# A change to a kernel

A Trainium2 kernel in raw Bass. Each change is traced through the code before it is run; then its result is given, and at the end why.

## The inputs

From the reference program:

~~~python
D_MODEL = 1024
BATCH = 1
SEQ = 256
DEPTH = 2
N_MIXERS = 2
D_PLE = 256
D_FF = 2816
RMS_EPS = 1e-6
SSD_EXPAND = 2
SSD_D_INNER = SSD_EXPAND * D_MODEL
SSD_HEAD_DIM = 64
SSD_HEADS = SSD_D_INNER // SSD_HEAD_DIM
SSD_GROUPS = 8
SSD_D_STATE = 128
SSD_CONV = 5
SSD_CHUNK = 128
SSD_BC = SSD_GROUPS * SSD_D_STATE
SSD_CONV_DIM = SSD_D_INNER + 4 * SSD_BC
SSD_IN_DIM = SSD_D_INNER + SSD_CONV_DIM + 2 * SSD_HEADS
GRID_W = 64
NA_HEAD_DIM = 64
NA_HEADS = D_MODEL // NA_HEAD_DIM
NA_WIN_ROWS = 8
NA_WIN_COLS = 16
NA_QBLOCK_COLS = 16
NA_KBLOCK_COLS = NA_QBLOCK_COLS + NA_WIN_COLS
NA_RPB_ROWS = 2 * NA_WIN_ROWS - 1
NA_RPB_COLS = 2 * NA_WIN_COLS - 1
N_SSD_LAYERS = (DEPTH + 1) // 2
N_NA_LAYERS = DEPTH // 2
DEPTH_2 = 1
HEAD_DIM = 64
N_HEADS_SB = 8
N_HEADS_FOX = 8
N_HEADS_MOBA = 8
BRANCH_WIDTH = 8 * HEAD_DIM
N_BRANCH = 3
D_FF_2 = 4 * D_MODEL
Q_BLOCK = 128
MOBA_BLOCK = 256
MOBA_TOPK = 3
MOBA_Q_CHUNK = 32
NEG_INF = -1e30
FORGET_BIAS_INIT = 2.0
def setup_inputs(seed=0):
    out = dict(first_inputs(seed))
    for name, value in second_inputs(seed + 1).items():
        if name != "x":
            out[name + "_2"] = value
    return out
def setup_inputs(seed=0):
    import zlib
    import numpy as np
    out = dict(_drawn_inputs(seed))
    spreads = {}
    factors = {'ffn1_norm': 4.668,
     'ffn2_norm': 7.13,
     'ple_norm': 27.648,
     'ple_post_norm': 21.557,
     'ssd_d': 7.285,
     'ssd_norm': 4.05,
     'na_q_norm': 24.889,
     'na_k_norm': 28.426,
     'na_rpb': 64.0,
     'norm_mix_2': 7.272,
     'norm_mlp_2': 17.704,
     'norm_final_2': 7.432,
     'b_forget_2': 2.8}
    for name, (base, spread) in spreads.items():
        noise = np.random.default_rng([zlib.crc32(name.encode()), seed]).standard_normal(out[name].shape)
        drawn = base * np.exp(spread * noise) if base else spread * noise
        out[name] = __import__('jax').numpy.asarray(drawn.astype(out[name].dtype))
    for name, factor in factors.items():
        out[name] = (out[name] * factor).astype(out[name].dtype)
    return out
~~~

## The kernel

This version passes the check below. Parts that the changes do not touch are left out, as marked.

~~~python
# ... lines 1 to 3 stand in the diff
from concourse import mybir
F32 = mybir.dt.float32
F32R = mybir.dt.float32r
ALU = mybir.AluOpType
ACT = mybir.ActivationFunctionType
AX = mybir.AxisListType.X
P = 128
D = 1024
EPS = 1e-6
BIG = 1e30
# ... lines 14 to 20 stand in the diff
C_CM = C_REL + 384
C_NA = C_CM + 128
# ... lines 23 to 58 left out
GROUPS = {
    "t_sums": "cum cumT dtm fcum fgm", "t_scores": "nscore tscore", "t_turned": "npT tturn xT", "t_values": "values tval",
    "a_gates": "aexp dtabs dtexp dtln lnd ct fabs fexp fln", "a_exp": "nexp texp sexp", "a_turned": "pt s2",
    "a_softplus": "spabs spexp spln", "a_split": "oThi oShi mixhi m_hi pThi", "a_nonlinear": "relu ftmp sig psig",
    "v_gates": "fgT dtT zs dt dta dtadd dtpos nml later fgadd lsg cq yms qgain pms", "v_max": "nmax tmax", "v_recip": "nrec trec",
# ... lines 64 to 70 stand in the diff
    def __init__(self, sems, known):
        self.sems, self.known = sems, known
        self.noted, self.count = {}, {}
    def sig(self, name, *key, by=1):
        sem = SEMAPHORE.get(name, name)
        self.count[sem] = self.count.get(sem, 0) + by
        self.noted[(name,) + key] = self.count[sem]
        return self.sems[sem], by
    def at(self, name, *key):
        return SEMAPHORE.get(name, name), self.known[(name,) + key] if self.known else 0
class Lane:
    def __init__(self, e, sems):
        self.e, self.sems, self.met, self.n, self.ready = e, sems, {}, 0, 0
    def wait_ge(self, name, value):
        if self.met.get(name, 0) < value:
            self.e.wait_ge(self.sems[name], value)
            self.met[name] = value
# ... lines 88 to 92 left out
class Names:
    def __init__(self, make):
        self.make, self.held = make, {}
    def __getitem__(self, name):
        if name not in self.held:
            self.held[name] = self.make(name)
        return self.held[name]
def f(x):
    return x.bitcast(F32)
def flat(x):
    return x.rearrange("p a b -> p (a b)")
def wsrc(w, k0, nk, c0, nc_):
# ... lines 105 to 118 stand in the diff
        for c in range(11):
            if extra is not None and c in (0, 2):
                p.add(("pproj", extra, c // 2), [wsrc(dr["ple_w_proj"][extra], 0, 2, c * 256, 512)], 2, 512)
# ... lines 122 to 138 stand in the diff
                p.add(("pgate", i, c, k), [wsrc(dr["ple_w_gate"][i], 4 * k, 4, c * 512, 512)], 4, 512)
    ffn(0, dr["ffn1_w_gu"][0], dr["ffn1_w_down"][0])
    w = dr["ssd_w_in"][0]
    p.add(("dt",), [wsrc(w, 0, 8, 8192, 64)], 8, 64)
    for label in SSD_TILES:
        if label[0] == "bc":
            base = 4096 + 2048 * label[2] + label[1] * P
            p.add(label, [wsrc(w, 0, 8, base, P), wsrc(w, 0, 8, base + 1024, P)], 8, 256)
# ... lines 147 to 176 left out
    for c in range(8):
        for k in range(2):
            p.add(("mup", c, k), [wsrc(dr["w_up_2"][0], 4 * k, 4, c * 512, 512)], 4, 512)
    for c in range(2):
        for y in range(8):
            p.add(("mdown", c, y), [wsrc(dr["w_down_2"][0], 4 * y, 4, c * 512, 512)], 4, 512)
    return p
SSD_TILES = [label for g in range(7) for label in (("z", g), ("x", g), ("bc", g, 0), ("bc", g, 1))]
# ... lines 185 to 191 stand in the diff
QUARTERS = ((0, 0), (0, 1), (1, 0), (1, 1))
QK_COL = (0, 1536, 3080)
GCOL = [PR_N, PR_N + 8, PR_N + 16, PR_N + 24, PR_N + 32, PR_N + 40, PR_N + 48, PR_N + 56, PR_MIX2, PR_MLP2]
def part(label, t, c, nco=2):
    return ("w_rel",) + label if t == 1 and c == nco - 1 else ("part",) + label + (t, c)
class Rot:
    def __init__(self, *ids):
        self.ids, self.i, self.held = ids, 0, set()
    def take(self):
        while True:
            b = self.ids[self.i % len(self.ids)]
            self.i += 1
            if b not in self.held:
                self.held.add(b)
                return b
# ... lines 207 to 213 left out
    for what, x in uses:
# ... lines 215 to 249 left out
    for what, m in three_steps():
# ... lines 251 to 268 left out
        elif what in ("logs", "sums"):
# ... lines 270 to 273 left out
def half(label, t):
    return (("w_rel",) if t else ("half",)) + label
def pair(c):
# ... lines 277 to 286 left out
def programs(dr, mem, banks, plan, ev):
    sig, at = ev.sig, ev.at
# ... lines 289 to 294 left out
    ss, ms, rs = st[:, 0:4], st[:, 4:6], st[:, 6:8]
    tile = plan.index
# ... lines 297 to 318 stand in the diff
        return st[:, 33 + 2 * (r % 2) + t:34 + 2 * (r % 2) + t]
    rsb = hwb[:, 0:256]
# ... lines 321 to 336 left out
    def named(label):
        return ("w_rel",) + label
# ... lines 339 to 356 left out
    def slot(label, j):
# ... lines 358 to 360 left out
    def block(label, j):
        return 2 * label[1] + j if label[0] == "x" else 16 + 16 * label[2] + 8 * j + label[1]
# ... lines 363 to 377 left out
    def itself(g, t):
        F0, B1, _, _ = weights(g)
# ... lines 380 to 382 left out
    def across(g, d):
        F0, B1, _, _ = weights(g)
        return B1[:, :, 0:P] if d else F0[:, :, P:256]
    def before_weights(g):
        if g == len(PREP) + 1:
            return ("w_rel",) + SSD_TILES[-1]
# ... lines 389 to 392 left out
    def sync(S):
        e = S.e
# ... lines 395 to 412 stand in the diff
                S.wait_ge(*at("y", 7))
            e.dma_start(mem["pT"][:, :, :], dr["pT"][i]).then_inc(*sig("d_pt", i, by=16))
# ... lines 415 to 421 stand in the diff
        def begin(n, i):
            ks = OPENING[n][i]
            k, z = ks[0], ks[-1] + 1
            slot = wview("raw", n)
            for c, src in enumerate(plan.tiles[n][0]):
                e.dma_start(slot[:, k:z, 256 * c:256 * c + 256], src[:, k:z, :]).then_inc(*sig(f"d_k{n}{i}", by=16))
        def residual(t, c):
            e.dma_start(h[:, t, chunk(c)], xsrc[:, t, chunk(c)]).then_inc(*sig(f"d_x{t}{c}", by=16))
# ... lines 430 to 432 left out
        residual(0, 1)
        residual(1, 1)
# ... lines 435 to 441 stand in the diff
                table()
# ... lines 443 to 445 left out
        for t in range(2):
            for c in range(2):
                S.wait_ge(*at("out", t, c))
                e.dma_start(outd[:, t, chunk(c)], xn[:, t, chunk(c)]).then_inc(*sig("d_out", t, c, by=16))
        S.wait_ge(*at("d_out", 1, 1))
        e.nop()
    def tensor(T):
# ... lines 453 to 461 left out
        def take(*label):
            n = T.n
            T.n += 1
            if tile[label] != n:
                raise ValueError(label)
            T.wait_ge(*at("w_hi", n))
            T.wait_ge(*at("w_lo", n))
            return wview("whi", n), wview("wlo", n)
        def featmajor(out, hi, lo, j, rhi, rlo, nk=8):
            for k in range(nk):
                mm(out, hi[:, k, j:j + P], rhi[:, k, :], k == 0, False)
                mm(out, hi[:, k, j:j + P], rlo[:, k, :], False, False)
                last = mm(out, lo[:, k, j:j + P], rhi[:, k, :], False, k == nk - 1)
            return last
        def tokmajor(outs, hi, lo, xhi, xlo, k0, nk, first, final, xw=None):
            for k in range(nk):
                for t in range(2):
# ... lines 479 to 489 left out
                    for o, z in cols:
                        last = mm(o, xl, hi[:, k, z], False, final and k == nk - 1)
# ... lines 492 to 501 left out
        def token_block(la, lb, bs, xhi, xlo, xw=None, between=None):
# ... lines 503 to 506 left out
        def token_half(x, label, bs, xhi, xlo, xw=None):
# ... lines 508 to 510 left out
            for t in range(2):
                for k in range(4):
# ... lines 513 to 520 left out
                    last = mm(banks[bs[t]], xl, hi[:, k, :], False, kk == 7)
                if x or t:
                    last.then_inc(*sig(*(half(label, t) if x else named(label))))
        def first_block(r, la, lb, bs, late=True):
            clear(*bs)
            for x, label in enumerate((la, lb)):
                hi, lo = take(*label)
                for t in range(2):
# ... lines 529 to 533 left out
                    for k in range(4):
                        T.wait_ge(*at("hTlo", r, t, 4 * x + k))
                        last = mm(banks[bs[t]], hTlo[:, 4 * x + k, t * P:(t + 1) * P], hi[:, k, :], False, 4 * x + k == 7)
# ... lines 537 to 540 left out
        def opening_block(la, lb, bs):
# ... lines 542 to 547 left out
            for x, label in enumerate((la, lb)):
# ... lines 549 to 553 left out
                for k in range(4):
# ... lines 555 to 557 left out
                    for t in range(2):
# ... lines 559 to 565 left out
                        last = mm(banks[bs[t]], xh, lo[:, k, :], False, 4 * x + k == 7)
                        if k == 3 and (t or x):
                            last.then_inc(*sig(*(half(label, t) if x else named(label))))
        def closing_block(labels, bs, xhi, xlo, first):
            held, k0 = [], first
            for label in labels:
                hi, lo = take(*label)
                held.append((label, hi, lo, k0))
                k0 += hi.shape[1]
            for t in range(2):
                for i, (label, hi, lo, kk) in enumerate(held):
                    nk = hi.shape[1]
                    for k in range(nk):
                        xh, xl = (y[:, kk + k, t * P:(t + 1) * P] for y in (xhi, xlo))
                        mm(banks[bs[t]], xh, hi[:, k, :], kk + k == 0, False)
                        mm(banks[bs[t]], xh, lo[:, k, :], False, False)
                        last = mm(banks[bs[t]], xl, hi[:, k, :], False, kk + k + 1 == k0)
                    if t:
                        last.then_inc(*sig(*named(label)))
                    elif i == len(held) - 1:
                        last.then_inc(*sig(*half(label, 0)))
# ... lines 587 to 590 left out
        def down(name, xhi, xlo, tiles, r, turn_last):
# ... lines 592 to 603 left out
        def ffn(i, r, extra=None):
            fa, aThi, aTlo = mem["fa"], mem["aThi"], mem["aTlo"]
# ... lines 606 to 627 left out
        def mixed_down(i, r, turn_last):
            aThi, aTlo, dThi = mem["aThi"], mem["aTlo"], mem["dThi"]
            tok = (slice(0, P), slice(P, 256))
            def block_of(k, t):
                return aThi[:, k, tok[t]], aTlo[:, k, tok[t]]
            def difference(j, x):
                return dThi[:, j, x, :], dTlo(j)[:, x, :]
            def three_products(b, stationary, hi, lo, start, stop):
                xh, xl = stationary
# ... lines 637 to 696 stand in the diff
            def turn_a(c):
# ... lines 698 to 714 left out
        def ple_first(i, c, between=None):
# ... lines 716 to 720 left out
            for t in range(2):
                for k in range(2):
# ... lines 723 to 725 left out
                    last = mm(banks[6 + t], xl, hi[:, k, :], False, k == 1)
# ... lines 727 to 753 left out
        def raw_tiles():
# ... lines 755 to 761 left out
            def raw(name, k):
# ... lines 763 to 808 left out
            def sums():
                o = banks[6]
                clear(6)
                T.wait_ge(*at("d_c2"))
                T.wait_ge(*at("dta"))
                ones = one.to_broadcast([P, P])
                mm(o[:, 0:32], U, dta[:, 0, 0:32], True, True)
                mm(o[:, 32:64], LO, dta[:, 0, 32:64], True, False)
                mm(o[:, 32:64], ones, dta[:, 1, 32:64], False, True)
                mm(o[:, 64:96], U, dta[:, 1, 0:32], True, False)
                mm(o[:, 64:96], ones, dta[:, 0, 0:32], False, True)
                mm(o[:, 96:128], LO, dta[:, 1, 32:64], True, True).then_inc(*sig("cum"))
                empties[6] = ("nml",)
                clear(7)
                for u, (t, d) in enumerate(UNITS):
                    done = mm(banks[7][0:32, u * P:u * P + P], dta[:, t, 32 * d:32 * d + 32], (U, LO)[d], True, t == d)
                    if t != d:
                        done = mm(banks[7][0:32, u * P:u * P + P], dta[:, 1 - t, 32 * d:32 * d + 32], ones, False, True)
                done.then_inc(*sig("cumT"))
                empties[7] = ("ct",)
# ... lines 829 to 1156 left out
            def sums():
                b = thbank["sums"]
                clear(b)
                T.wait_ge(*at("lsg"))
                mm(banks[b][:, 0:8], U, lsg[:, 0, :], True, True)
                mm(banks[b][:, 8:16], U, lsg[:, 1, :], True, False)
                mm(banks[b][:, 8:16], one.to_broadcast([P, P]), lsg[:, 0, :], False, True).then_inc(*sig("fcum"))
                empties[b] = ("cq",)
# ... lines 1165 to 1280 left out
    def scalar(A):
# ... lines 1282 to 1284 left out
        def copy(out, in_, **kw):
            return e.activation(out, in_, ACT.Identity, **kw)
        def ahead(m):
# ... lines 1288 to 1297 stand in the diff
            n = A.n
            A.n += 1
            if tile[label] != n:
                raise ValueError(label)
            ahead(n + NSPL - hold)
# ... lines 1303 to 1329 left out
        def down(name, tiles, r):
# ... lines 1331 to 1339 left out
        def ffn(i, r, extra=None):
            fa, aThi = mem["fa"], mem["aThi"]
# ... lines 1342 to 1348 stand in the diff
                    A.wait_ge(*at("dsum", i, c - 2))
                copy(mem["araw"][:, c % 2, :], b).then_inc(*sig("araw", i, c))
                copy(aThi[:, 2 * c, 0:P], b[:, 0:P])
                copy(aThi[:, 2 * c + 1, :], b[:, 256:512]).then_inc(*sig("aThi", i, c))
            def high_d(c):
                A.wait_ge(*at("dsum", i, c))
                d = mem["dsum"][:, c % 2, :]
# ... lines 1356 to 1378 stand in the diff
                else:
                    late_quarters(r)
            for c in range(11):
# ... lines 1382 to 1384 left out
                take("up", i, c, 0)
# ... lines 1386 to 1389 left out
                take("up", i, c, 1)
                for t in range(2):
                    A.wait_ge(*at(*half(("up", i, c, 1), t)))
                    A.wait_ge(*at("rs", r, t))
# ... lines 1394 to 1400 stand in the diff
            def high_a(c):
                for t in range(2):
                    A.wait_ge(*at("turn_m", c, t))
                    copy(mem["mThi"][:, 4 * c:4 * c + 4, t * P:(t + 1) * P], split4(banks[4 + t])).then_inc(*sig("mThi", c, t))
            for c in range(8):
# ... lines 1406 to 1409 left out
                for t in range(2):
                    A.wait_ge(*at(*half(("mup", c, 1), t)))
# ... lines 1412 to 1414 left out
                    act(mem["fm"][:, t, :], banks[pair(c)[t]], ACT.Relu, scale=rstd(9, t)).then_inc(*sig("relu", c, t))
            for _ in down(("mdown",), 8, 10):
                high_a(7)
        def ple_load(i):
            A.wait_ge(*at("d_pt", i))
            copy(mem["pThi"][:, :, :], mem["pT"][:, :, :]).then_inc(*sig("pThi", i))
# ... lines 1421 to 1446 left out
        def ssd():
# ... lines 1448 to 1463 left out
            def fetch(n):
                src = bass.AP(dr["cum"].tensor, dr["cum"].offset + (n % 2 * 64 + n // 2 * 4) * P, [[0, P], [32 * P, 2], [1, 4 * P]])
# ... lines 1466 to 1468 left out
                elif n >= 2:
                    last = n - (2 if n < HALVES else 3)
# ... lines 1471 to 1671 left out
        def three():
# ... lines 1673 to 1749 left out
            mix = mem["mix"]
# ... lines 1751 to 1795 left out
        e.dma_start(rows[:, 64:128], dr["ssd_a_log"].rearrange("a b c -> a (b c)").partition_broadcast(P)).then_inc(*sig("d_r", 1, by=16))
        e.dma_start(rows[:, 160:168], dr["b_forget_2"].partition_broadcast(P)).then_inc(*sig("d_r", 3, by=16))
# ... lines 1798 to 1807 left out
        e.dma_start(mem["row"][:, :], dr["norm_final_2"].rearrange("(a d) -> a d", a=1).partition_broadcast(P)).then_inc(*sig("d_row", 2, by=16))
        mlp()
    def vector(V):
        e = V.e
        def tt(out, a, b, op):
            return e.tensor_tensor(out, a, b, op)
        def stt(out, a, s, b, op0, op1):
            return e.scalar_tensor_tensor(out, a, s, b, op0, op1)
        def ahead(m):
            while V.ready < min(m, len(plan.tiles)):
# ... lines 1818 to 1824 stand in the diff
            V.n += 1
            if tile[label] != n:
                raise ValueError(label)
            ahead(n + NSPL - hold)
# ... lines 1829 to 1831 left out
        def low(r, t, c):
            V.wait_ge(*at("hThi", r, t, 4 * c + 3))
            for i in range(4):
                k = 4 * c + i
                hi, lo = (x[:, k, t * P:(t + 1) * P] for x in turned_into(r))
                stt(lo, banks[turn_bank(r, t, c)][:, i * P:(i + 1) * P], prm[:, GCOL[r] + k:GCOL[r] + k + 1], f(hi), ALU.mult, ALU.subtract).then_inc(*sig("hTlo", r, t, k))
# ... lines 1838 to 1845 left out
        def residual(r, t, c, event, b, scalar):
            V.wait_ge(*at(*event))
            stt(h[:, t, chunk(c)], banks[b], scalar, h[:, t, chunk(c)], ALU.mult, ALU.add).then_inc(*sig("h", r, t, c))
# ... lines 1849 to 1852 left out
        def down(name, tiles, r, scalars):
# ... lines 1854 to 1862 left out
            for t in range(2):
                residual(r, t, 1, half(name + (1, tiles - 1), t), ACC[1][t], scalars[t])
                mean_square(10, t)
            take(*name, 1, tiles - 1)
        def ffn(i, r, extra=None):
            fa, aThi, aTlo = mem["fa"], mem["aThi"], mem["aTlo"]
# ... lines 1869 to 1875 stand in the diff
                tt(aTlo[:, 2 * c + 1, :], b[:, 256:512], f(aThi[:, 2 * c + 1, :]), ALU.subtract).then_inc(*sig("aTlo", i, c))
            def low_d(c):
                V.wait_ge(*at("dThi", i, c))
                d = mem["dsum"][:, c % 2, :]
                tt(aTlo[:, 2 * c, P:256], d[:, 0:P], f(aThi[:, 2 * c, P:256]), ALU.subtract)
                tt(flat(dTlo(c)), d[:, P:512], f(flat(mem["dThi"][:, c, :, :])), ALU.subtract).then_inc(*sig("dTlo", i, c))
            def merged():
# ... lines 1883 to 1889 stand in the diff
                stt(wm, banks[5], 0.5, um, ALU.mult, ALU.add).then_inc(*sig("wm", i))
                stt(h[:, 1, chunk(1)], banks[4], 0.5, h[:, 1, chunk(1)], ALU.mult, ALU.add).then_inc(*sig("h22p", i))
# ... lines 1892 to 1920 stand in the diff
                    scaled(1)
                else:
                    late_quarters(r)
            for c in range(11):
# ... lines 1925 to 1932 left out
                take("up", i, c, 1)
                for t in range(2):
                    V.wait_ge(*at("ftmp", i, c, t))
# ... lines 1936 to 1942 stand in the diff
            def low_a(c):
                for t in range(2):
                    V.wait_ge(*at("mThi", c, t))
                    dst = (slice(None), slice(4 * c, 4 * c + 4), slice(t * P, (t + 1) * P))
                    tt(mem["mTlo"][dst], split4(banks[4 + t]), f(mem["mThi"][dst]), ALU.subtract).then_inc(*sig("mTlo", c, t))
# ... lines 1948 to 1958 left out
        def ple_load(i):
            V.wait_ge(*at("pThi", i))
            tt(mem["pTlo"][:, :, :], mem["pT"][:, :, :], f(mem["pThi"][:, :, :]), ALU.subtract).then_inc(*sig("pTlo", i))
# ... lines 1962 to 2324 left out
                    e.tensor_copy(cq[:, :, :], split3(banks[thbank["sums"]][:, 0:16])).then_inc(*sig("cq"))
# ... lines 2326 to 2390 left out
    def gpsimd(G):
        e = G.e
        def tt(out, a, b, op):
            return e.tensor_tensor(out, a, b, op)
# ... lines 2395 to 2413 left out
        def natt():
            def roots(i):
                c6 = NA_CHUNKS[i]
                which, c = c6 // 2, c6 % 2
                for t in range(2):
                    slot = 2 * which + t
# ... lines 2420 to 2446 left out
        def three():
            for what, n in three_steps():
                if what == "keep" and n in (3, 7):
                    br = n // 4
                    G.wait_ge(*at("oShi", br))
                    tt(flat(mem["oS"][:, 2 * br + 1, :, :]), flat(mem["oT"][:, br * 4:br * 4 + 4, :]), f(flat(mem["oS"][:, 2 * br, :, :])),
                       ALU.subtract).then_inc(*sig("oSlo_p", br))
        def differences(i, c):
            a, d = mem["araw"][:, c % 2, :], mem["dsum"][:, c % 2, :]
            pairs = lambda x: x.rearrange("p (x c) -> p x c", x=2)
            outer = bass.AP(a.tensor, a.offset, [list(list(a.ap)[0]), [384, 2], [1, P]])
            G.wait_ge(*at("araw", i, c))
            if c >= 2:
                G.wait_ge(*at("dTlo", i, c - 2))
            tt(pairs(d[:, 0:256]), a[:, P:256].unsqueeze(1).to_broadcast([P, 2, P]), outer, ALU.subtract).then_inc(*sig("dpair", i, c))
            G.wait_ge(*at("dpair", i, c))
# ... lines 2463 to 2499 stand in the diff
        rstds(3)
# ... lines 2501 to 2511 left out
    return dict(S=sync, T=tensor, A=scalar, V=vector, G=gpsimd)
def layout(nc):
    at = [16512]
    mem = {}
    def put(name, shape, dt=F32, offset=None):
        size = int(np.prod(shape[1:])) * 4
        o = at[0] if offset is None else offset
        mem[name] = nc.alloc_sbuf_tensor_at(name, list(shape), dt, offset=o)
        if offset is None:
            at[0] += (size + 63) // 64 * 64
        return o + (size + 63) // 64 * 64
# ... lines 2523 to 2529 left out
    hT0 = at[0]
    put("hThi", [P, 8, 256], F32R)
    put("hTlo", [P, 8, 256], F32R)
    a0 = at[0]
# ... lines 2534 to 2545 left out
    phase(("aThi", [P, 22, 256], F32R), ("aTlo", [P, 22, 256], F32R), ("ftmp", [P, 2, 256]), ("fa", [P, 2, 256]), ("pp", [P, 2, D]),
# ... lines 2547 to 2558 stand in the diff
    put("fm", [P, 2, 512], F32, z + 72 * 1024)
# ... lines 2560 to 2586 left out
def build(nc, dr):
    mem = layout(nc)
    with ExitStack() as ctx:
        banks = [ctx.enter_context(nc.psum_tensor(f"bank{i}", [P, 512], F32))[:, :] for i in range(8)]
        sems = Names(lambda name: ctx.enter_context(nc.semaphore("s_" + name)))
        plan = plan_of(dr)
# ... lines 2593 to 2598 left out
        block = ctx.enter_context(nc.Block())
        @block.sync
        def _(e):
            engines["S"](Lane(e, sems))
        @block.scalar
        def _(e):
            engines["A"](Lane(e, sems))
        @block.vector
        def _(e):
            engines["V"](Lane(e, sems))
        @block.gpsimd
        def _(e):
            engines["G"](Lane(e, sems))
        @block.tensor
        def _(e):
# ... lines 2614 to 2621 left out
def kernel(**inputs):
# ... lines 2623 to 2631 left out
    prm.append(columns(np.repeat(a["ssd_d"][0], 64)))
# ... lines 2633 to 2637 left out
    dr, ins = {}, {}
# ... lines 2639 to 2644 stand in the diff
    r = run_bass_kernel_spmd(nc, [ins], core_ids=[0])
    return r.results[0]["out_0"]
~~~

## The check

Each version is built for the chip and then run in the instruction-level simulator with its race detector on. The run must end, and the outputs must be finite and agree with the reference within bounds. A version can fail by a data race, a semaphore race, a deadlock, NaN or inf, wrong values, a read of memory that it has not written, or a refusal by the build. The simulator fills memory that was never written with NaN and refuses most reads of bytes that still belong to an earlier tile. The race detector takes semaphore waits and drains, with what follows from them, as order. Queue order serves between TensorE's matmuls and transposes, except in the row-tile case below; on another engine it does not order a compute instruction's write after an earlier compute instruction's read, whatever the distance. It also counts as data races, when nothing orders them, two engines on one PSUM bank and 32-partition quadrant, reads included; two matmuls from different row tiles of one tiling mode into one bank and quadrant; and two Pool instructions in which different Q7 cores both read or both write the same 16 partitions, the cores being counted from each operand's start partition. A wait on an engine's compute instruction covers its earlier compute instructions. Most reads of SBUF or PSUM bytes last written under another tensor's name are refused, padding included.

## Change 1, to the kernel above

~~~diff
--- before.py
+++ after.py
@@ -1,3 +1,4 @@
+import itertools
 from contextlib import ExitStack
 import numpy as np
 import concourse.bass as bass
@@ -14,7 +15,8 @@
 TOP = 3e38
 NRAW, NSPL = 4, 3
 TILE = 2048
-PAIRS = 7
+PAIRS = (3, 7, 7, 7)
+MIX = [(i, j) for i in range(4) for j in range(PAIRS[i])]
 C_ID, C_HALF = 0, 128
 C_U, C_LO, C_SU, C_SL, C_NLO = (130 + 128 * i for i in range(5))
 C_REL = 770
@@ -64,7 +66,7 @@
     "v_weights": "nnorm tfin", "v_logits": "tadd", "v_split": "oSlo oTlo mixlo m_lo pTlo", "v_qstat": "qss qms",
     "v_mix": "lifted mixed", "g_rstd": "rs prs qrs yrs", "t_products": "cbf cbb", "t_outputs": "y yrow", "v_weigh": "wmul wsum least",
     "a_weigh": "exps", "v_outputs": "yev yg yTlo", "a_outputs": "yThi ysq", "g_differences": "dpair droot dsum",
-    "g_sums": "tfirst tsecond tsum", "g_merged": "h12 h22", "v_merged": "h11 um wm h21 h22p h12p",
+    "g_merged": "h12 h22", "v_merged": "h11 um wm h21 h22p h12p",
 }
 SEMAPHORE = {name: group for group, names in GROUPS.items() for name in names.split()}
 class Events:
@@ -105,14 +107,11 @@
     return w[k0 * P:(k0 + nk) * P, c0:c0 + nc_].rearrange("(k p) c -> p k c", p=P)
 class Plan:
     def __init__(self):
-        self.tiles, self.index, self.raws, self.raw_of = [], {}, [], {}
+        self.tiles, self.index = [], {}
     def add(self, label, pieces, a, b):
         n = len(self.tiles)
         self.index[label] = n
         self.tiles.append((pieces, a, b))
-        if pieces:
-            self.raw_of[n] = len(self.raws)
-            self.raws.append(n)
 def plan_of(dr):
     p = Plan()
     def ffn(i, up, down, extra=None):
@@ -122,17 +121,17 @@
             for k in range(2):
                 p.add(("up", i, c, k), [wsrc(up, 4 * k, 4, x * 2816 + c * 256, 256) for x in range(2)], 4, 512)
         def rest(c, y):
-            k0, nk = REST[c, y]
+            k0, nk = down_tiles(PAIRS[i])[1][c, y]
             p.add(("down", i, c, y), [wsrc(down, k0, nk, c * 512, 512)], nk, 512)
-        rest(0, 0)
-        for j in range(PAIRS):
-            p.add(("paired", i, j), [wsrc(down, 2 * j, 2, 512, 512), wsrc(down, 2 * j, 2, 0, 512)], 2, 1024)
-            p.add(("mixed", i, j), None, 4, 512)
-            if j == 1:
-                rest(1, 0)
-        rest(0, 1)
-        rest(1, 1)
-        rest(1, 2)
+        order, tiles, last = down_tiles(PAIRS[i])
+        for what, x in order:
+            if what == "rest":
+                rest(*x)
+            else:
+                p.add(("paired", i, x), [wsrc(down, 2 * x, 2, 0, 512), wsrc(down, 2 * x + 1, 1, 512, 512)], 3, 512)
+                p.add(("mixed", i, x), [dr["mix"][i, x]], 4, 512)
+        for x in last:
+            rest(*x)
     def ple(i):
         for c in range(2):
             for k in range(2):
@@ -185,7 +184,25 @@
 SSD_TILES += [("x", 7), ("bc", 7, 0), ("bc", 7, 1), ("z", 7)]
 OPENING = (((0,), (1,), (2, 3)), ((0, 1), (2, 3)))
 PREP = (8, 16, 24)
-REST = {(0, 0): (14, 4), (0, 1): (18, 4), (1, 0): (14, 2), (1, 1): (16, 4), (1, 2): (20, 2)}
+BEATS = ((1, 2, 3, 4, 5, 6, 7), (1, 3, 5, 7), (1, 4, 7), (0, 1, 2, 3, 4))
+SSD_BEATS = (1, 25, 3)
+def down_tiles(pairs):
+    tiles, middle, last = {}, ([], []), [(0, 18, 22), (1, 16, 20), (1, 20, 22)]
+    for c, end in ((0, 18), (1, 16)):
+        for k in range(2 * pairs, end, 4):
+            middle[c].append((c, len(middle[c])))
+            tiles[middle[c][-1]] = (k, min(4, end - k))
+    closing = []
+    for c, k, end in last:
+        closing.append((c, sum(x[0] == c for x in tiles)))
+        tiles[closing[-1]] = (k, end - k)
+    others = [x for pair in itertools.zip_longest(middle[1], middle[0][1:]) for x in pair if x]
+    order = [("rest", middle[0][0])]
+    for j in range(pairs):
+        order.append(("pair", j))
+        if others:
+            order.append(("rest", others.pop(0)))
+    return order + [("rest", x) for x in others], tiles, closing
 HALVES = 2 * len(PREP) + 2
 NA_CHUNKS = (0, 2, 4, 1, 3, 5)
 NA_OUT = ((0, 0), (1, 0), (0, 1), (1, 1))
@@ -297,22 +314,12 @@
     nabank, thbank = na_banks(), three_banks()
     def wview(name, n):
         _, a, b = plan.tiles[n]
-        slot = plan.raw_of[n] % NRAW if name == "raw" else n % NSPL
-        return mem[name][:, slot, 0:a * b].rearrange("p (a b) -> p a b", a=a)
+        slots = NRAW if name == "raw" else NSPL
+        return mem[name][:, n % slots, 0:a * b].rearrange("p (a b) -> p a b", a=a)
     labels = list(plan.index)
-    def columns_of_tile(n):
+    def wflat(name, n, slots):
         _, a, b = plan.tiles[n]
-        return slice(512 if labels[n][0] == "paired" else 0, a * b)
-    def wsplit(name, n):
-        return mem[name][:, n % NSPL, columns_of_tile(n)]
-    def wsource(n):
-        if labels[n][0] == "mixed":
-            return mem[f"ts{labels[n][2] % 3}"][:, :]
-        return mem["raw"][:, plan.raw_of[n] % NRAW, columns_of_tile(n)]
-    def landed(n):
-        if labels[n][0] == "mixed":
-            return at("tsum", *labels[n][1:])
-        return at(f"d_w{plan.raw_of[n] % NRAW}", n)
+        return mem[name][:, n % slots, 0:a * b]
     def dTlo(c):
         return mem["dTloA"][:, c, :, :] if c < 5 else mem["dTloB"][:, c - 5, :, :]
     def rstd(r, t):
@@ -395,18 +402,21 @@
         xsrc = dr["x"].rearrange("a (t p) d -> p (a t) d", p=P)
         def load(n):
             pieces, a, b = plan.tiles[n]
-            q, slot = plan.raw_of[n], wview("raw", n)
-            if q >= NRAW:
-                m = plan.raws[q - NRAW]
-                last = (m,) if m > 1 else (m, 3)
+            slot = wview("raw", n)
+            if n >= NRAW:
+                last = (n - NRAW,) if n - NRAW > 1 else (n - NRAW, 3)
                 S.wait_ge(*at("w_hi", *last))
                 S.wait_ge(*at("w_lo", *last))
-                if labels[m][0] == "paired":
-                    S.wait_ge(*at("tsum", *labels[m][1:]))
+            if labels[n][0] == "paired":
+                e.dma_start(slot[:, 0:2, :], pieces[0]).then_inc(*sig(f"d_w{n % NRAW}", n, by=16))
+                e.dma_start(slot[:, 2:3, :], pieces[1]).then_inc(*sig(f"d_w{n % NRAW}", n, by=16))
+                return
+            if labels[n][0] == "mixed":
+                S.wait_ge(*at("m_last", *labels[n][1:]))
             c = 0
             for src in pieces:
                 wd = src.shape[2]
-                e.dma_start(slot[:, :, c:c + wd], src).then_inc(*sig(f"d_w{q % NRAW}", n, by=16))
+                e.dma_start(slot[:, :, c:c + wd], src).then_inc(*sig(f"d_w{n % NRAW}", n, by=16))
                 c += wd
         def pos(i):
             if i == 0:
@@ -415,7 +425,7 @@
             e.dma_start(mem["row"][:, :], dr["ple_post_norm"][i:i + 1, :].partition_broadcast(P)).then_inc(*sig("d_row", i, by=16))
         def table():
             rp = dr["rpb"]
-            S.wait_ge(*at("w_rel", "mixed", 2, PAIRS - 1))
+            S.wait_ge(*at("w_rel", "mixed", 2, PAIRS[2] - 1))
             for y in range(2):
                 src = bass.AP(rp.tensor, 464 - 249 - 15 - (4 - y) * 31, [[1, 64], [465, 16], [1, 250]])
                 e.dma_start(mem["tb"][64 * y:64 * y + 64, :, 0:250], src).then_inc(*sig("d_tb", y, by=16))
@@ -435,7 +445,7 @@
         begin(1, 0)
         begin(1, 1)
         e.dma_start(cst[:, 130:NCST], dr["cst"][:, 130:NCST]).then_inc(*sig("d_c2", by=16))
-        for n in plan.raws[2:]:
+        for n in range(2, len(plan.tiles)):
             if n == tile["yout", 7] + 5:
                 pos(0)
             if n == tile["qkv", NA_CHUNKS[1], 0]:
@@ -637,60 +647,64 @@
                 mm(banks[b], xh, hi, start, False)
                 mm(banks[b], xh, lo, False, False)
                 return mm(banks[b], xl, hi, False, stop)
-            def rest(c, y, bs, starts):
-                k0, nk = REST[c, y]
+            order, tiles, last = down_tiles(PAIRS[i])
+            def rest(c, y):
+                k0, nk = tiles[c, y]
+                bs = (2, 3) if c else (6, 7)
+                starts = (not c and y == 0, y == 0)
                 label = ("down", i, c, y)
                 hi, lo = take(*label)
                 T.wait_ge(*at("aTlo", i, (k0 + nk - 1) // 2))
                 for k in range(nk):
                     for t in range(2):
-                        last = three_products(bs[t], block_of(k0 + k, t), hi[:, k, :], lo[:, k, :], starts[t] and k == 0, False)
-                last.then_inc(*sig(*named(label)))
+                        done = three_products(bs[t], block_of(k0 + k, t), hi[:, k, :], lo[:, k, :], starts[t] and k == 0, False)
+                done.then_inc(*sig(*named(label)))
             def seven(j):
-                first, final = j == 0, j == PAIRS - 1
+                first, final = j == 0, j == PAIRS[i] - 1
                 hi, lo = take("paired", i, j)
                 T.wait_ge(*at("aTlo", i, j))
                 T.wait_ge(*at("dTlo", i, j))
-                three_products(0, block_of(2 * j, 0), hi[:, 0, 512:1024], lo[:, 0, 512:1024], first, final)
-                three_products(2, difference(j, 2), hi[:, 1, 0:512], lo[:, 1, 0:512], first, False)
-                three_products(6, block_of(2 * j + 1, 0), hi[:, 1, 512:1024], lo[:, 1, 512:1024], False, False).then_inc(
+                three_products(0, block_of(2 * j, 0), hi[:, 0, :], lo[:, 0, :], first, final)
+                three_products(2, difference(j, 2), hi[:, 2, :], lo[:, 2, :], first, False)
+                three_products(6, block_of(2 * j + 1, 0), hi[:, 1, :], lo[:, 1, :], False, False).then_inc(
                     *sig("w_rel", "paired", i, j))
                 hi, lo = take("mixed", i, j)
                 if first:
                     clear(4)
                 three_products(4, difference(j, 0), hi[:, 0, :], lo[:, 0, :], first, final)
-                three_products(5, block_of(2 * j, 1), hi[:, 1, :], lo[:, 1, :], first, final)
-                three_products(1, difference(j, 1), hi[:, 2, :], lo[:, 2, :], first, final)
-                three_products(7, block_of(2 * j + 1, 1), hi[:, 3, :], lo[:, 3, :], False, False).then_inc(*sig("w_rel", "mixed", i, j))
+                three_products(5, block_of(2 * j, 1), hi[:, 3, :], lo[:, 3, :], first, final)
+                three_products(1, difference(j, 1), hi[:, 1, :], lo[:, 1, :], first, final)
+                three_products(7, block_of(2 * j + 1, 1), hi[:, 2, :], lo[:, 2, :], False, False).then_inc(*sig("w_rel", "mixed", i, j))
             clear(6, 7)
-            rest(0, 0, (6, 7), (True, True))
+            rest(0, 0)
             turn_last()
             clear(0, 1, 2, 3, 5)
-            for j in range(PAIRS):
-                seven(j)
-                if j == 1:
-                    rest(1, 0, (2, 3), (False, True))
+            for what, x in order[1:]:
+                if what == "rest":
+                    rest(*x)
+                else:
+                    seven(x)
             for b, event in ((0, "um"), (1, "um"), (4, "h12p"), (5, "wm")):
                 empties[b] = (event, i)
-            closing_block([("down", i, 0, 1)], (6, 7), aThi, aTlo, REST[0, 1][0])
+            closing_block([("down", i) + last[0]], (6, 7), aThi, aTlo, tiles[last[0]][0])
             residual_in(r, 0, (6, 7))
-            held, k0 = [], REST[1, 1][0]
-            for y in (1, 2):
-                hi, lo = take("down", i, 1, y)
-                held += [(hi[:, k, :], lo[:, k, :], y) for k in range(REST[1, y][1])]
+            held, k0 = [], tiles[last[1]][0]
+            for x in last[1:]:
+                hi, lo = take("down", i, *x)
+                held += [(hi[:, k, :], lo[:, k, :]) for k in range(tiles[x][1])]
             T.wait_ge(*at("aTlo", i, 10))
             for t in range(2):
-                for k, (hi, lo, y) in enumerate(held):
-                    last = three_products(2 + t, block_of(k0 + k, t), hi, lo, False, k == len(held) - 1)
+                for k, (hi, lo) in enumerate(held):
+                    done = three_products(2 + t, block_of(k0 + k, t), hi, lo, False, k == len(held) - 1)
                     if t == 0 and k == 2:
                         turn(r, 0, 0)
                     if t == 0 and k == 3:
                         turn(r, 1, 0)
                     if t and r == 1 and k == 1:
                         turn(1, 0, 1)
-                    if t and k == REST[1, 1][1] - 1:
-                        last.then_inc(*sig(*named(("down", i, 1, 1))))
-                last.then_inc(*sig(*half(("down", i, 1, 2), t)))
+                    if t and k == tiles[last[1]][1] - 1:
+                        done.then_inc(*sig(*named(("down", i) + last[1])))
+                done.then_inc(*sig(*half(("down", i) + last[2], t)))
             residual_in(r, 1, (2, 3))
         def mlp():
             fa, aThi, aTlo = mem["fm"], mem["mThi"], mem["mTlo"]
@@ -1288,10 +1302,10 @@
             while A.ready < min(m, len(plan.tiles)):
                 n = A.ready
                 A.ready += 1
-                A.wait_ge(*landed(n))
+                A.wait_ge(*at(f"d_w{n % NRAW}", n))
                 if n >= NSPL:
                     A.wait_ge(*at(*named(labels[n - NSPL])))
-                copy(wsplit("whi", n), wsource(n)).then_inc(*sig("w_hi", n))
+                copy(wflat("whi", n, NSPL), wflat("raw", n, NRAW)).then_inc(*sig("w_hi", n))
         split4 = lambda x: x.rearrange("p (a b) -> p a b", a=4)
         split2 = lambda x: x.rearrange("p (a b) -> p a b", a=2)
         def take(*label, hold=0):
@@ -1342,7 +1356,7 @@
             def high_a(c):
                 A.wait_ge(*at("turn_a", i, c))
                 b = banks[4 + c % 2]
-                if c >= PAIRS:
+                if c >= PAIRS[i]:
                     copy(flat(aThi[:, 2 * c:2 * c + 2, :]), b).then_inc(*sig("aThi", i, c))
                     return
                 if c >= 2:
@@ -1356,23 +1370,25 @@
                 copy(aThi[:, 2 * c, P:256], d[:, 0:P])
                 copy(flat(mem["dThi"][:, c, :, :]), d[:, P:512]).then_inc(*sig("dThi", i, c))
             def mixed_down(r):
+                order, _, last = down_tiles(PAIRS[i])
                 take("down", i, 0, 0)
                 high_a(10)
-                for j in range(PAIRS):
-                    take("paired", i, j)
-                    take("mixed", i, j)
-                    if j == 1:
-                        take("down", i, 1, 0)
-                A.wait_ge(*at("w_rel", "paired", i, PAIRS - 1))
+                for what, x in order[1:]:
+                    if what == "rest":
+                        take("down", i, *x)
+                        continue
+                    take("paired", i, x)
+                    take("mixed", i, x)
+                A.wait_ge(*at("w_rel", "paired", i, PAIRS[i] - 1))
                 copy(flat(mem["ftmp"][:, :, :]), banks[0], scale=0.5).then_inc(*sig("root", i))
-                take("down", i, 0, 1)
-                take("down", i, 1, 1)
+                take("down", i, *last[0])
+                take("down", i, *last[1])
                 early_quarters(r)
                 early_squares(r)
                 if r == 1:
                     square(1, 0, 1)
                     high(1, 0, 1)
-                take("down", i, 1, 2)
+                take("down", i, *last[2])
                 if r == 1:
                     square(1, 1, 1)
                     high(1, 1, 1)
@@ -1394,7 +1410,7 @@
                     if c:
                         A.wait_ge(*at("fa", i, c - 1, t))
                     act(mem["ftmp"][:, t, :], bank_half(pair(c)[t], 0), ACT.Silu, scale=rstd(r, t)).then_inc(*sig("ftmp", i, c, t))
-                if 1 <= c <= PAIRS:
+                if 1 <= c <= PAIRS[i]:
                     high_d(c - 1)
             mixed_down(r + 1)
         def mlp():
@@ -1818,7 +1834,7 @@
                 n = V.ready
                 V.ready += 1
                 V.wait_ge(*at("w_hi", n))
-                tt(wsplit("wlo", n), wsource(n), f(wsplit("whi", n)), ALU.subtract).then_inc(*sig("w_lo", n))
+                tt(wflat("wlo", n, NSPL), wflat("raw", n, NRAW), f(wflat("whi", n, NSPL)), ALU.subtract).then_inc(*sig("w_lo", n))
         split4 = lambda x: x.rearrange("p (a b) -> p a b", a=4)
         def take(*label, hold=0):
             n = V.n
@@ -1869,7 +1885,7 @@
             def low_a(c):
                 V.wait_ge(*at("aThi", i, c))
                 b = banks[4 + c % 2]
-                if c >= PAIRS:
+                if c >= PAIRS[i]:
                     tt(flat(aTlo[:, 2 * c:2 * c + 2, :]), b, f(flat(aThi[:, 2 * c:2 * c + 2, :])), ALU.subtract).then_inc(*sig("aTlo", i, c))
                     return
                 tt(aTlo[:, 2 * c, 0:P], b[:, 0:P], f(aThi[:, 2 * c, 0:P]), ALU.subtract)
@@ -1883,7 +1899,7 @@
                 um, wm = flat(mem["ftmp"][:, :, :]), flat(fa[:, :, :])
                 V.wait_ge(*at("root", i))
                 stt(h[:, 0, chunk(0)], banks[0], 0.5, h[:, 0, chunk(0)], ALU.mult, ALU.add).then_inc(*sig("h11", i))
-                V.wait_ge(*at("w_rel", "mixed", i, PAIRS - 1))
+                V.wait_ge(*at("w_rel", "mixed", i, PAIRS[i] - 1))
                 stt(um, banks[1], 0.5, um, ALU.mult, ALU.subtract).then_inc(*sig("um", i))
                 stt(h[:, 0, chunk(1)], banks[4], 0.5, h[:, 0, chunk(1)], ALU.mult, ALU.add).then_inc(*sig("h12p", i))
                 V.wait_ge(*at("um", i))
@@ -1892,29 +1908,31 @@
                 V.wait_ge(*at("wm", i))
                 tt(h[:, 1, chunk(0)], h[:, 1, chunk(0)], wm, ALU.subtract).then_inc(*sig("h21", i))
             def mixed_down(r):
+                order, _, last = down_tiles(PAIRS[i])
                 take("down", i, 0, 0)
                 low_a(10)
-                for j in range(PAIRS):
-                    take("paired", i, j)
-                    take("mixed", i, j)
-                    if j == 1:
-                        take("down", i, 1, 0)
+                for what, x in order[1:]:
+                    if what == "rest":
+                        take("down", i, *x)
+                        continue
+                    take("paired", i, x)
+                    take("mixed", i, x)
+                take("down", i, *last[0])
                 merged()
-                take("down", i, 0, 1)
                 V.wait_ge(*at("h21", i))
                 for t in range(2):
-                    residual(r, t, 0, half(("down", i, 0, 1), t), 6 + t, 0.5)
-                take("down", i, 1, 1)
+                    residual(r, t, 0, half(("down", i) + last[0], t), 6 + t, 0.5)
+                take("down", i, *last[1])
                 early_quarters(r)
                 V.wait_ge(*at("h22", i))
                 for t in range(2):
-                    residual(r, t, 1, half(("down", i, 1, 2), t), 2 + t, 0.5)
+                    residual(r, t, 1, half(("down", i) + last[2], t), 2 + t, 0.5)
                     if r == 1 and t == 0:
                         low(1, 0, 1)
                         mean_square(1, 0)
                 if r == 1:
                     scaled(0)
-                take("down", i, 1, 2)
+                take("down", i, *last[2])
                 if r == 1:
                     mean_square(1, 1)
                     low(1, 1, 1)
@@ -1936,7 +1954,7 @@
                     if c:
                         V.wait_ge(*at("turn_a", i, c - 1))
                     stt(fa[:, t, :], bank_half(pair(c)[t], 1), rstd(r, t), mem["ftmp"][:, t, :], ALU.mult, ALU.mult).then_inc(*sig("fa", i, c, t))
-                if 1 <= c <= PAIRS:
+                if 1 <= c <= PAIRS[i]:
                     low_d(c - 1)
             mixed_down(r + 1)
         def mlp():
@@ -2463,37 +2481,52 @@
             tt(d[:, 256:384], a[:, 384:512], d[:, 0:P], ALU.subtract).then_inc(*sig("droot", i, c))
             G.wait_ge(*at("droot", i, c))
             tt(d[:, 384:512], a[:, 256:384], d[:, 256:384], ALU.subtract).then_inc(*sig("dsum", i, c))
-        def sums(i, j):
-            n = tile["paired", i, j]
-            w, o = mem["raw"][:, plan.raw_of[n] % NRAW, :], mem[f"ts{j % 3}"][:, :]
-            halves = lambda x: x.rearrange("p (x c) -> p x c", x=2)
-            G.wait_ge(*landed(n))
-            if j >= 3:
-                G.wait_ge(*at("w_lo", tile["mixed", i, j - 3]))
-            elif j:
-                G.wait_ge(*at("w_rel", "up", i, 10, 1))
-            else:
-                G.wait_ge(*at("dTlo", i, PAIRS - 1))
-            tt(halves(o[:, 0:1024]), halves(w[:, 512:1536]), w[:, 0:512].unsqueeze(1).to_broadcast([P, 2, 512]), ALU.add).then_inc(*sig("tfirst", i, j))
-            G.wait_ge(*at("tfirst", i, j))
-            tt(o[:, 1024:1536], o[:, 0:512], w[:, 1024:1536], ALU.add).then_inc(*sig("tsecond", i, j))
-            G.wait_ge(*at("tsecond", i, j))
-            tt(o[:, 1536:2048], o[:, 1024:1536], w[:, 1536:2048], ALU.add).then_inc(*sig("tsum", i, j))
+        def block(i, j, c, k):
+            w = dr["ffn1_w_down" if i % 2 == 0 else "ffn2_w_down"][i // 2]
+            return w[256 * j + 128 * k:256 * j + 128 * k + 128, 512 * c:512 * c + 512].unsqueeze(1)
+        def ready(step, n):
+            if 0 <= n < len(MIX):
+                G.wait_ge(*at(step, *MIX[n]))
+        def mix(b):
+            ready("m_copy", b - 1)
+            ready("m_first", b - 2)
+            ready("m_second", b - 3)
+            ready("m_last", b - 4)
+            if b < len(MIX):
+                i, j = MIX[b]
+                e.dma_start(dr["mix"][i, j], block(i, j, 1, 0).to_broadcast([P, 4, 512])).then_inc(*sig("m_copy", i, j, by=16))
+            if 0 <= b - 1 < len(MIX):
+                i, j = MIX[b - 1]
+                e.dma_start(dr["mix"][i, j, :, 0:3, :], block(i, j, 0, 0).to_broadcast([P, 3, 512]), accum_op=ALU.add).then_inc(*sig("m_first", i, j, by=16))
+            if 0 <= b - 2 < len(MIX):
+                i, j = MIX[b - 2]
+                e.dma_start(dr["mix"][i, j, :, 1:4, :], block(i, j, 1, 1).to_broadcast([P, 3, 512]), accum_op=ALU.add).then_inc(*sig("m_second", i, j, by=16))
+            if 0 <= b - 3 < len(MIX):
+                i, j = MIX[b - 3]
+                e.dma_start(dr["mix"][i, j, :, 2:3, :], block(i, j, 0, 1), accum_op=ALU.add).then_inc(*sig("m_last", i, j, by=16))
+        def mix_at(n):
+            G.wait_ge(*at("w_hi", n))
+            mix(next(beats))
         def ffn(i, extra=None):
-            for c in range(PAIRS):
-                differences(i, c)
+            n = tile["up", i, 0, 0]
+            for c in range(11):
+                if c < PAIRS[i]:
+                    differences(i, c)
                 if c == 2 and extra is not None:
                     ple_rstd(extra)
-            for j in range(PAIRS):
-                sums(i, j)
+                if c in BEATS[i]:
+                    mix_at(tile["up", i, c, 0])
             G.wait_ge(*at("h12p", i))
             tt(h[:, 0, chunk(1)], h[:, 0, chunk(1)], flat(mem["ftmp"][:, :, :]), ALU.add).then_inc(*sig("h12", i))
             G.wait_ge(*at("wm", i))
             G.wait_ge(*at("h22p", i))
             tt(h[:, 1, chunk(1)], h[:, 1, chunk(1)], flat(mem["fa"][:, :, :]), ALU.add).then_inc(*sig("h22", i))
+        beats = iter(range(len(MIX) + 3))
         rstds(0)
         ffn(0)
         rstds(1)
+        for k in range(*SSD_BEATS):
+            mix_at(tile[SSD_TILES[k]])
         ssd()
         rstds(2)
         ffn(1, 0)
@@ -2547,12 +2580,9 @@
           ("sg", [P, 2, D]), ("xn", [P, 2, D]), ("pT", [P, 2, 256]), ("pThi", [P, 2, 256], F32R), ("pTlo", [P, 2, 256], F32R))
     put("araw", [P, 2, 512], F32, z + 64 * 1024)
     put("dsum", [P, 2, 512], F32, z + 68 * 1024)
-    put("ts0", [P, TILE], F32, z + 64 * 1024)
-    put("ts1", [P, TILE], F32, hT0)
-    put("ts2", [P, TILE], F32, hT0 + 8 * 1024)
-    put("dThi", [P, PAIRS, 3, P], F32R, a0)
+    put("dThi", [P, 7, 3, P], F32R, a0)
     put("dTloA", [P, 5, 3, P], F32R, z + 56 * 1024)
-    put("dTloB", [P, PAIRS - 5, 3, P], F32R, z + 72 * 1024)
+    put("dTloB", [P, 2, 3, P], F32R, z + 72 * 1024)
     put("rThi", [P, 8, 256], F32R, z + 48 * 1024)
     put("rTlo", [P, 8, 256], F32R, z + 56 * 1024)
     phase(("mThi", [P, 32, 256], F32R), ("mTlo", [P, 32, 256], F32R))
@@ -2639,6 +2669,7 @@
     for name, v in arrays.items():
         ins["in_" + name] = v
         dr[name] = nc.dram_tensor("in_" + name, v.shape, F32, kind="ExternalInput").ap()
+    dr["mix"] = nc.dram_tensor("mix", (4, 7, P, 4, 512), F32, kind="Internal").ap()
     dr["cum"] = nc.dram_tensor("cum", (4, 32, P), F32, kind="Internal").ap()
     dr["out"] = nc.dram_tensor("out_0", (1, 256, D), F32, kind="ExternalOutput").ap()
     build(nc, dr)
~~~

### Trace

1. The hunks, in diff order.
 - Constants: `PAIRS` becomes (3,7,7,7), and `MIX` lists 24 (i,j). `g_sums` is dropped from the groups.
 - Plan: raw slots are now indexed by `n % NRAW`. "paired" is 3x512. "mixed" is a loaded tile 4x512 from DRAM `mix`. `down_tiles`, `BEATS` and `SSD_BEATS` are new.
 - Sync: `load` has a two-DMA form for paired and an `m_last` wait for mixed. `table` waits on PAIRS[2]-1.
 - TensorE: `rest` and `seven` re-index the weight blocks, and the closing uses `last`.
 - ScalarE and VectorE: splits use `wflat`, limits use PAIRS[i], and `merged` comes after the first closing take.
 - Pool: `sums` is gone. Four DRAM-to-DRAM DMAs per block go on `m_copy/m_first/m_second/m_last`.
 - Layout: `ts0..2` are removed. Kernel: DRAM `mix` (4,7,P,4,512) is added.

2. Do `down_tiles` cover all 22 rows of each half?
 - pairs=3, c=0: (6,4),(10,4),(14,4), closing (0,3)=(18,4).
 - pairs=3, c=1: (6,4),(10,4),(14,2), closing (1,3)=(16,4) and (1,4)=(20,2). Pairs cover rows 0..5, so the total is 22.
 - pairs=7: (0,0)=(14,4), (1,0)=(14,2), closings (18,4), (16,4), (20,2), the old REST table.
 - Order for 3: rest00, pair0, rest10, pair1, rest01, pair2, rest11, rest02, rest12. Plan, T, A and V all iterate this list, and each `take` compares the tile number.

3. Do the mixed blocks hold the same sums? Write W(c,k).
 - Old raw was W10,W00,W11,W01. Old sums: o0=W00+W10, o1=W11+W10, o2=o0+W11, o3=o2+W01.
 - New: the copy puts W10 in 0..3, first adds W00 to 0..2, second adds W11 to 1..3, last adds W01 to 2. So m0=W10+W00, m1=m0+W11, m2=all four, m3=W10+W11.
 - T: `difference(j,0)` with hi 0, `block_of(2j,1)` with hi 3, `difference(j,1)` with hi 1, `block_of(2j+1,1)` with hi 2. These map to old 0,1,2,3 correctly.
 - Paired: rows 0,1 are W00,W01 and row 2 is W11. Bank 0 uses hi 0, bank 2 hi 2, bank 6 hi 1, matching the old W00, W11, W01.

4. Start flags. `rest(0,0)` starts 6 and 7. Pair 0 starts bank 2 (`first`), then rest(1,0) has starts (False, True) and starts bank 3. Later rests have (False, False). Pair 0 precedes rest(1,0) in both orders, so no flag wipes a partial sum. Stops fall in the closings.

5. Do the beats suffice?
 - There are 24+3=27. Consumers: ffn0 7, `range(1,25,3)` 8, ffn1 4, ffn2 3, ffn3 5, which is 27. The iterator is created inside `gpsimd`, so it is fresh on each pass.
 - `m_last` of index n is issued at beat n+3. Index 2, (0,2), is beat 5, at c=6 of ffn0. Index 9, (1,6), is beat 12, inside the SSD beats (7..14). Index 16 is beat 19, ffn2 at c=1. Index 23 is beat 26, ffn3 at c=4. Each is gated by the `w_hi` of a tile planned before the mixed tile it feeds, so Sync cannot block it.

6. Are the accumulates ordered? Beat b waits `m_copy` b-1, `m_first` b-2, `m_second` b-3, `m_last` b-4. It then issues copy b, first b-1, second b-2, last b-3.
 - First b-1 follows the wait on copy b-1, second b-2 follows first b-2, and last b-3 follows second b-3.
 - The Trainium skill's DMA page requires waiting for the earlier DMA's full semaphore before an accumulate on the same bytes, and that is what happens.
 - Edges: beat 0 issues only the copy, and beat 26 only last 23. In flight together are four different blocks on four different semaphores, each with one DMA outstanding, so no wait can be met by another's increments.

7. Operand legality. Accumulate is issued from gpsimd, the engine for it. The zero step is only in the source, and destinations name each element once. Shapes are [P,4,512], [P,3,512] and [P,1,512] on both sides. Sync reads `mix` after `m_last`, which covers all four steps.

8. Raw slots. Load n waits `w_hi` and `w_lo` of n-4. The old `tsum` wait protected Pool's read of raw, and Pool no longer reads raw. Paired posts 16+16 on one semaphore and A waits for the later count, so both have landed. The split covers 1536 columns, all written.

9. Removed waits of `sums`: `w_lo` of mixed j-3, `w_rel up 10,1`, `dTlo PAIRS-1`. They guarded writes to ts0..2, which are gone. `araw` and `dsum` keep their own: A waits `dsum` c-2, and Pool waits `araw` c and `dTlo` c-2. For i=0, c>=3 takes the plain copy, which fills both tokens, and `high_d`/`low_d` run for 0..2, just what `seven` waits on.

10. Could Pool block in ffn? At c it does `differences(c)` and then waits `w_hi` of up c,0, which is older than `araw` c. The `m_*` waits concern DMAs already issued. No cycle.

11. Could the moved `merged` deadlock? V's take of last[0] splits to tile n+2, needing A's `w_hi` n+2 and hence `w_rel` n-1: mixed 6, or rest (1,2) for i=0. T reaches either without `merged`. A's root copy waits only on paired PAIRS-1. The closings use banks 6,7,2,3 while V reads 0,1,4,5. Their tiles are split by that take, so T is not starved.

12. Pool waits `w_hi` of SSD tiles 1..22 before `ssd()`. Does something earlier depend on Pool's ssd work? That body is left out. The Pool group shown, `rs prs qrs yrs`, suggests only y's root, and "y" seems to finish after the input tiles. Not proven.

13. Sync `table` waits mixed(2,6) at a qkv tile, later in the plan. Other uses of integer `PAIRS` or `plan.raws` in omitted lines are not visible.

14. Layout. `dThi` 7x3x128 and `dTloB` 2x3x128 keep their sizes and nothing grows. DRAM `mix` is fully written for the (i,j) read.

15. Weighing. No fault follows from the printed lines. The riskiest access is the chain of DRAM accumulates, closed by `ready("m_copy", b - 1)` and its companions, with Sync's `m_last` wait behind them. What remains is the unseen Pool ssd body. The forecast is a pass.

Verdict before the run: it passes the check (chance of passing: 84 in 100).

### Result

The version passed the check. It also gave the right result on a Trainium2 chip.

## Why change 1 passed

A near version failed with a semaphore race:

~~~text
SemaphoreRace: SP (I-226) waits for semaphore $211 s_m_last >= 16, which can be met by Pool (I-6525) (incremented it to 16) and also by Pool (I-6525) (incremented it to 16), Pool (I-6541) (incremented it to 48): on hardware the wait may pass after either.
~~~

From that version to this one:

~~~diff
--- before.py
+++ after.py
@@ -2492,4 +2492,5 @@
             ready("m_first", b - 2)
             ready("m_second", b - 3)
+            ready("m_last", b - 4)
             if b < len(MIX):
                 i, j = MIX[b]
~~~

The place most easily broken is the `m_last` semaphore. Beat `b` issues the last accumulate of block `b - 3` and beat `b + 1` that of block `b - 2`, both adding 16 to it, and SP waits on it before loading a mixed tile. `ready("m_last", b - 4)` makes Pool wait for the previous last accumulate, issued one beat earlier, before it issues the next. One such DMA is then outstanding at a time.

The near version lacks that line. Its waits on `m_copy`, `m_first` and `m_second` order the steps of a block but never make the next last accumulate wait for the previous one. The message names SP's wait `s_m_last >= 16`: Pool I-6525 can meet it, and so can I-6525 together with I-6541, whose increment reaches 48. By the counts, I-6541 is likely the third last accumulate.

The checker's rule is that an increment which a wait did not count must be ordered after the wait or after the increments that the wait counted; here the next last accumulate is ordered after neither. The Trainium skill's DMA page gives the chip's side: a DMA's increments come from engines that finish independently, so a later DMA in flight on one semaphore can fill the count before the earlier has landed. SP could then read an unfinished `mix` block. That harm in the near version is not run on a chip.

The trace in hindsight. The forecast was right. Step 6 decided it: it lists the wait on `m_last` b-4 and concludes "each with one DMA outstanding", exactly what the near version lacks. One sentence of step 4 is too wide: "Stops fall in the closings" holds for banks 2, 3, 6 and 7, while banks 0, 1, 4 and 5 take their stop from `final` in the last pair. The recount agrees: 24 blocks and 27 beats (7 + 8 + 4 + 3 + 5), with the last accumulates of indices 2, 9, 16 and 23 at beats 5, 12, 19 and 26. Step 12 rested on the left-out Pool `ssd` body and step 13 on left-out uses of `PAIRS` and `plan.raws`. The pass settles both for this version: it builds and does not hang. The correct result on a chip agrees, though one correct chip result is not a proof of order.

To carry over. When DMAs of successive blocks share one semaphore in a software pipeline, check for every stage, the last included, that the issuing engine issues the next DMA only after the previous block's DMA of that stage has completed, or after the waits that count the previous one. Waits on the earlier stages need not supply that order.
